# A change to a kernel

A Trainium2 kernel in raw Bass for eight cores. Each change is traced through the code before it is run; then its result is given, and at the end why.

## The inputs

From the reference program:

~~~python
D_MODEL = 1024
BATCH = 1
SEQ = 512
DEPTH = 1
N_META = 16
N_HEADS = 16
N_KV_HEADS = 4
HEAD_DIM = 64
Q_GROUP = N_HEADS // N_KV_HEADS
WINDOW = 128
BLOCK = 128
SSM_WIDTH = D_MODEL // 2
SSM_GROUP_CH = 16
SSM_GROUPS = SSM_WIDTH // SSM_GROUP_CH
SSM_STATE = 64
N_DIR = 2
DT_MIN = 1e-3
DT_MAX = 1e-1
D_FF = 2816
EPS = 1e-6
NEG = -1e30
ATTN_Q = N_HEADS * HEAD_DIM
ATTN_KV = N_KV_HEADS * HEAD_DIM
SPLITS = [ATTN_Q, ATTN_Q + ATTN_KV, ATTN_Q + 2 * ATTN_KV,
          ATTN_Q + 2 * ATTN_KV + SSM_WIDTH,
          ATTN_Q + 2 * ATTN_KV + SSM_WIDTH + D_MODEL]
IN_COLS = ATTN_Q + 2 * ATTN_KV + SSM_WIDTH + 2 * D_MODEL
kernel_name = "hybrid_s5_swa_macaron_encoder"
~~~

The reference program's inputs, by name, type and shape, before any split over the cores:

~~~text
x: float32 [1, 512, 1024]
meta_tokens: float32 [16, 1024]
ffn1_norm: float32 [1, 1024]
ffn1_w_gate: float32 [1, 1024, 2816]
ffn1_w_up: float32 [1, 1024, 2816]
ffn1_w_down: float32 [1, 2816, 1024]
mix_norm: float32 [1, 1024]
w_in: float32 [1, 1024, 4096]
ssm_lam_re: float32 [1, 2, 32, 64]
ssm_lam_im: float32 [1, 2, 32, 64]
ssm_log_dt: float32 [1, 2, 32]
ssm_b_re: float32 [1, 2, 32, 64, 16]
ssm_b_im: float32 [1, 2, 32, 64, 16]
ssm_c_re: float32 [1, 2, 32, 16, 64]
ssm_c_im: float32 [1, 2, 32, 16, 64]
ssm_d: float32 [1, 512]
ssm_w_glu: float32 [1, 512, 512]
attn_sink: float32 [1, 16]
w_branch_ssm: float32 [1, 512, 1024]
w_branch_attn: float32 [1, 1024, 1024]
w_out: float32 [1, 1024, 1024]
ffn2_norm: float32 [1, 1024]
ffn2_w_gate: float32 [1, 1024, 2816]
ffn2_w_up: float32 [1, 1024, 2816]
ffn2_w_down: float32 [1, 2816, 1024]
final_norm: float32 [1024]
~~~

## The kernel

This version passes the check below. Parts that the changes do not touch are left out, as marked.

~~~python
import math
from contextlib import ExitStack
import numpy as np
import concourse.bass as bass
from concourse import mybir
F32 = mybir.dt.float32
F32R = mybir.dt.float32r
ALU = mybir.AluOpType
ACT = mybir.ActivationFunctionType
AX = mybir.AxisListType
CORES = 8
P = 128
D = 1024
KD = D // P
SEQ, META = 512, 16
T = META + SEQ
OWN = SEQ // CORES
PAIR = 2 * OWN
FULL = T // P
REST = T - FULL * P
FF = 2816
KF = FF // P
FH = KF // 2
HALF = T // 2
EPS = 1e-6
# ... lines 26 to 31 stand in the diff
KS = SSM // P
GB = P // CH
CHUNK = 8
NCH = T // CHUNK
OCH = OWN // CHUNK
PCH = 72
COL_Q, COL_K, COL_V = 0, HEADS * DH, (HEADS + KVH) * DH
COL_U = (HEADS + 2 * KVH) * DH
# ... lines 40 to 47 left out
TILES = HEADS // 2
# ... lines 49 to 57 left out
C_K = C_U + 2
C_V = C_K + 1
# ... lines 60 to 71 left out
ACC_BANK = [2, 3, 3, 3, 3, 3, 3, 1, 2, 3, 0, 1, 2] + [j % 2 for j in range(UP2)] + [2, 3]
# ... lines 73 to 91 left out
    slot, before, last = [], [], {}
# ... lines 93 to 97 left out
        before.append(last.get(n, OPENED[n] if n in (S_HI, S_HI + 1, S_X) else None))
# ... lines 99 to 107 left out
class Chain:
    def __init__(self, eng, sem):
        self.eng, self.sem, self.n = eng, sem, 0
    def __call__(self, ins):
        self.n += 1
        ins.then_inc(self.sem, 1)
        self.eng.wait_ge(self.sem, self.n)
def after(eng, sem, n):
    if n > 0:
        eng.wait_ge(sem, n)
def build(nc, tokens, key_distance, ssm_mask, ffn1_norm, ffn1_w_gate, ffn1_w_up, ffn1_w_down, mix_norm, w_in,
# ... lines 119 to 121 left out
    with ExitStack() as ctx:
        def sb(name, shape, dt=F32, stack=ctx):
            return stack.enter_context(nc.sbuf_tensor(name, shape, dt))
        def sem(name):
            return ctx.enter_context(nc.semaphore(name))
        with ExitStack() as s0:
            xh = sb("xh", [P, KD, T], F32R, s0)
            xl = sb("xl", [P, KD, T], F32R, s0)
        x_area = sb("x_area", [P, 2 * KD * T - CW])
        x_slot = sb("x_slot", [P, CW])
        at = 0
        def over_x(*shape):
            nonlocal at
            n = int(np.prod(shape))
            part = x_area[:, at:at + n]
            at += n
            dims = "abcd"[:len(shape)]
            return part.rearrange(f"p ({' '.join(dims)}) -> p {' '.join(dims)}", **dict(zip(dims, shape)))
# ... lines 140 to 155 stand in the diff
        with ExitStack() as s0:
            wh = sb("wh", [P, 2, CW], F32R, s0)
        wh_slot = sb("wh_slot", [P, 2, CW])
        ident = sb("ident", [P, P])
        fold = sb("fold", [P, OWN])
        ones = sb("ones", [P, P])
        gains = sb("gains", [P, 4, KD])
# ... lines 163 to 169 stand in the diff
        negslope = sb("negslope", [P, TILES])
        negsink = sb("negsink", [P, TILES])
        prm = sb("prm", [P, PRM_ROWS, GROUPS])
        mask = sb("mask", [P, NCH])
        h_own = sb("h_own", [P, KD, OWN])
        sums = sb("sums", [P, 2 * GB * PCH])
# ... lines 176 to 181 stand in the diff
        PS = ctx.enter_context(nc.psum_tensor("PS", [P, 8, 512], F32))
        with ExitStack() as s1:
            hT = sb("hT", [P, KD, T], stack=s1)
            gh = sb("gh", [P, FH, T], F32R, s1)
            gl = sb("gl", [P, FH, T], F32R, s1)
            t1 = sb("t1", [P, 2, T], stack=s1)
            t2 = sb("t2", [P, 2, T], stack=s1)
# ... lines 189 to 193 left out
            cpw = sb("cpw", [P, 2, GROUPS, CHUNK], stack=s1)
# ... lines 195 to 203 left out
        dt_raw = kern_row[0:GROUPS, 3 * P:3 * P + 2]
        power_tmp = [kern_row[:, (4 + q) * P:(5 + q) * P] for q in (0, 1)]
        with ExitStack() as s2:
            scan_tmp = sb("scan_tmp", [P, 4, GB, NCH], stack=s2)
            ta, tb = scan_tmp[:, 0:2], scan_tmp[:, 2:4]
            uT = scan_tmp[:].rearrange("p q g k -> p (q g k)").rearrange("p (b s k) -> p b s k", b=KS, s=CHUNK)
            U = sb("U", [P, GROUPS, NCH], stack=s2)
            w1b = sb("w1b", [P, 2, 2, GB, P], stack=s2)
            cpb = sb("cpb", [P, 2, 2, GB, P], stack=s2)
            toep = sb("toep", [P, 2, GB, P], stack=s2)
            eb = sb("eb", [P, 2, 2, GB, PCH], stack=s2)
            decay = sb("decay", [P, 2, GB, NCH], stack=s2)
            sin_ = sb("sin_", [P, 2, 2, GB, NCH], stack=s2)
# ... lines 217 to 228 stand in the diff
            arg = sb("arg", [P, KS * OWN], stack=s2)
            z = sb("z", [P, KS * OWN], stack=s2)
            sig = sb("sig", [P, KS, OWN], stack=s2)
            ysf = sb("ysf", [P, KS, OWN], stack=s2)
            mg = sb("mg", [P, 2, 2, KD // 2, OWN], stack=s2)
            sqo = sb("sqo", [P, KD, OWN], stack=s2)
            yas = sb("yas", [P, KD, OWN], stack=s2)
            f1 = sb("f1", [P, 2, 2, OWN], stack=s2)
            ssq_o = sb("ssq_o", [P, OWN], stack=s2)
            var_o = sb("var_o", [P, 1], stack=s2)
            rstd_o = sb("rstd_o", [P, 1], stack=s2)
            sb("to_w1b", [P, 2 * GROUPS * NCH - 3664], stack=s2)
            more = sb("more", [P, MORE + 1, CW], stack=s2)
# ... lines 242 to 248 stand in the diff
        phase_dram = nc.dram_tensor("phase_kept", [KS, P, 2 * GB * PCH], F32, kind="Internal").ap()
        toep_dram = nc.dram_tensor("toep_kept", [KS, CHUNK, CH, GB, P], F32, kind="Internal").ap()
        u_dram = nc.dram_tensor("u_regroup", [KS, GB, CH, CHUNK, NCH], F32, kind="Internal").ap()
        x_loaded = [sem("x_loaded0"), sem("x_loaded1")]
        gain_loaded, const_loaded, lam_loaded = (sem(n) for n in ("gain_loaded", "const_loaded", "lam_loaded"))
        consts_made, lam_dt, lam_tr = sem("consts_made"), sem("lam_dt"), sem("lam_tr")
        act_small, act_small_done, powers_ready = sem("act_small"), sem("act_small_done"), sem("powers_ready")
        dve_chain, pool_chain = sem("dve_chain"), sem("pool_chain")
        w_loaded = [sem(f"w_loaded{slot}") for slot in range(N_SLOTS)]
        w_hi, w_lo, chunk_done = sem("w_hi"), sem("w_lo"), sem("chunk_done")
        half_loaded = sem("half_loaded")
        x_tr, x_copied = sem("x_tr"), sem("x_copied")
        norms = [{k: sem(f"{k}_{n}") for k in ("sq_ready", "xh_ready", "sum_ready", "xl_ready", "ssq_mm", "var_ready",
                                               "rcol_ready", "diag_ready", "bcast_mm", "rstd_ready")} for n in (0, 1)]
        gate_mm, gate_scaled, silu_done, up_scaled, gg_ready, gh_ready, gl_ready, down_added = (sem(n) for n in (
            "gate_mm", "gate_scaled", "silu_done", "up_scaled", "gg_ready", "gh_ready", "gl_ready", "down_added"))
        (ssm_in, ct_mm, ct_ev, bb_ready, w1t_ready, w1t_mm, w1_ev, phase_ready, kernels_ready, lag_mm, lag_ev,
         krow_mm, krow_ev, lag0_ready, w1_kept, cp_kept, phase_kept, toep_kept) = (sem(n) for n in (
            "ssm_in", "ct_mm", "ct_ev", "bb_ready", "w1t_ready", "w1t_mm", "w1_ev", "phase_ready", "kernels_ready",
            "lag_mm", "lag_ev", "krow_mm", "krow_ev", "lag0_ready", "w1_kept", "cp_kept", "phase_kept", "toep_kept"))
        u_mm, u_ready, k_mm, k_ready, v_ready = (sem(n) for n in ("u_mm", "u_ready", "k_mm", "k_ready", "v_ready"))
        u_out, u_in = ([sem(f"{n}{i}") for i in (0, 1)] for n in ("u_out", "u_in"))
        xo_ready, q_ready = sem("xo_ready"), sem("q_ready")
        w1_in, cp_in, toep_in, phase_in = ([sem(f"{n}{par}") for par in (0, 1)] for n in (
            "w1_in", "cp_in", "toep_in", "phase_in"))
        decay_ready = sem("decay_ready")
        (sin_mm, sin_ev, sx_ready, u_own_ready, y_mm, y_rows, y_turned, y_ev, gelu_arg, gelu_exp, z_ready, picks_made
         ) = (sem(n) for n in (
# ... lines 277 to 284 stand in the diff
               for n in (2, 3)]
        silu2, gg2 = sem("silu2"), sem("gg2")
        down2_half, bcast_o_mm, stored = sem("down2_half"), sem("bcast_o_mm"), sem("stored")
        block = ctx.enter_context(nc.Block())
        F, B = slice(0, STATE), slice(STATE, P)
        def tile(t):
            return slice(t * P, min((t + 1) * P, T))
        def x_bank(k):
            return k + 1 if k < KD - 1 else 2
        def pair_of(bank):
            return PS[:, bank:bank + 2, 0:HALF]
        def in_halves(row):
            return row.rearrange("p (a n) -> p a n", a=2)
        def ssm_banks(c):
            part = c % (FH + KD)
            if part >= FH:
                return [2, 3, 6, 7]
            first = 4 * (1 - (c // (FH + KD) * FH + part) % 2)
# ... lines 303 to 310 stand in the diff
            for s in (w1_kept, cp_kept, phase_kept):
                eng.wait_ge(s, 16 * KS)
            eng.wait_ge(toep_kept, 16 * CHUNK * KS)
# ... lines 314 to 323 left out
            return more[:, n - S_MORE] if n < S_KEYS else keys_slot[:]
        def hi(c):
            return wh[:, c % 2]
# ... lines 327 to 333 stand in the diff
        def _(sp):
            def weight_chunk(c, parts, first_half=None):
                if BEFORE[c] is not None:
                    sp.wait_ge(chunk_done, BEFORE[c] + 1)
                elif S_ADDED <= SLOT[c] < S_HI:
                    all_kept(sp)
                elif S_MORE <= SLOT[c] < S_SCAN:
                    sp.wait_ge(sin_mm, 2 * KS)
                elif S_SCAN <= SLOT[c] < S_KEYS:
                    sp.wait_ge(y_mm, KS)
                elif SLOT[c] == S_KEYS:
                    sp.wait_ge(pv_mm, TILES)
                if first_half is not None:
                    sp.dma_start(*first_half).then_inc(half_loaded, 16)
                for dst, src in parts:
# ... lines 349 to 355 stand in the diff
            for half in (0, 1):
                cols = slice(half * D // 2, (half + 1) * D // 2)
                sp.dma_start(x_nat[0:REST, FULL, cols], tokens[FULL * P:T, cols]).then_inc(x_loaded[half], 16)
                sp.dma_start(x_nat[:, 0:FULL, cols], tokens[0:FULL * P, cols].rearrange("(t p) n -> p t n", p=P)
# ... lines 360 to 410 left out
            for h, part in enumerate(HALVES):
                sp.wait_ge(own[1]["xn_ready"], h + 1)
                sp.dma_start(out.rearrange("k p n -> p k n")[:, part], xn[:, part]).then_inc(stored, 16)
            sp.wait_ge(stored, 32)
        @block.gpsimd
        def _(pool):
# ... lines 417 to 433 left out
            def powers(tab, re, im):
# ... lines 435 to 438 left out
                for w in (1, 2, 4):
                    o = [prm[:, q + w + 1:q + 2 * w + 1] for q in (tab, tab + 9)]
                    lo = [prm[:, q + 1:q + w + 1] for q in (tab, tab + 9)]
# ... lines 442 to 451 left out
            pool.memset(ones[:], 1.0)
# ... lines 453 to 458 left out
            for t in range(TILES):
                for b in (0, 1):
                    slope = float(np.float32(2.0 ** (-8.0 * (2 * t + b + 1) / HEADS)))
                    step(pool.memset(negslope[b * OWN:(b + 1) * OWN, t:t + 1], -slope))
            pool.wait_ge(lam_loaded, 48)
            pool.tensor_copy(lam_raw[:, 2], dt_raw.unsqueeze(2).to_broadcast([GROUPS, 2, STATE])
# ... lines 465 to 471 stand in the diff
                    for dr in (0, 1):
                        pool.dma_start(c_raw[:, ri, dr * STATE:(dr + 1) * STATE],
                                       c_par[0, dr].rearrange("g c p -> (g c) p")[i * P:(i + 1) * P, :]
                                       ).then_inc(ssm_in, 16)
                for ri, b_par in enumerate((ssm_b_re, ssm_b_im)):
# ... lines 477 to 480 left out
            for k in range(KD):
                pool.wait_ge(norms[0]["sq_ready"], k + 1)
                pool.wait_ge(norms[0]["sum_ready"], k + 1)
                pool.tensor_tensor(ssum, ssum, t1[:, k % 2], ALU.add).then_inc(norms[0]["sum_ready"], 1)
# ... lines 485 to 570 left out
            def output_kernels_in(i):
                after(pool, y_mm, i - 1)
# ... lines 573 to 575 left out
            pool.wait_ge(chunk_done, C_U)
# ... lines 577 to 579 left out
            input_kernel_in(0)
            phases_in(0)
            for s in u_in:
# ... lines 583 to 593 stand in the diff
            phases_in(3)
            spread_decay(3)
            output_kernels_in(2)
            output_kernels_in(3)
            for s in own:
                pool.wait_ge(s["var_ready"], 1)
                pool.tensor_tensor(rstd_o[:], var_o[:], expo[:], ALU.pow).then_inc(s["rstd_ready"], 1)
        @block.tensor
        def _(pe):
# ... lines 603 to 610 left out
            def stand(bank, c, t0, nk, x_hi, x_lo, ready=None, from_k=0, beside=None):
                for k in range(nk):
                    if ready is not None:
                        pe.wait_ge(ready, from_k + k + 1)
                    cols = slice((t0 + k) * P, (t0 + k + 1) * P)
# ... lines 616 to 637 left out
            def sum_squares(n):
                s = norms[n]
                pe.wait_ge(s["sum_ready"], KD + 1)
                for t in range(FULL + 1):
                    cols = tile(t)
# ... lines 643 to 699 left out
            def up_chunk(f):
# ... lines 701 to 741 left out
                stand(4 * b + 2, c, KD, KD, xh, xl, beside=beside).then_inc(chunk_done, 1)
            def down_chunk(half, m):
# ... lines 744 to 758 left out
                stand(down_bank(half, m), c, 0, FH, gh, gl, gl_ready if m == 0 else None, half * FH, beside
                      ).then_inc(chunk_done, 1)
# ... lines 761 to 780 left out
            for j in (0, 1):
                c = C_U + j
                chunk_ready(c)
                for t in (0, 1):
# ... lines 785 to 788 left out
                    stand(2 * bt, c, t * KD, KD, xh, xl, norms[1]["xl_ready"] if bt == 0 else None
                          ).then_inc(chunk_done if t else u_mm, 1)
# ... lines 791 to 795 left out
            chunk_ready(C_K)
            for a in (0, 1):
                pe.wait_ge(u_ready, a + 1)
# ... lines 799 to 809 stand in the diff
                if n == 1:
                    pe.wait_ge(q_ready, 1)
                turn(B_Q + n)
            def own_chunk(n, k):
                c = C_Q + 2 * n + k
                chunk_ready(c)
                if k == 0:
# ... lines 817 to 820 left out
                    after(pe, gates_ev, n - 2)
                stream(ACC_BANK[B_Q + n], c, lambda j: xo[:, 4 * k + j, :], 4, k == 0, k == 1).then_inc(chunk_done, 1)
# ... lines 823 to 848 left out
            def turn_y(n):
                pe.wait_ge(y_rows, n + 1)
                for t in range(CHUNK):
                    for h in (0, 1):
                        o = PS[h * OWN:(h + 1) * OWN, 5, n * P:(n + 1) * P].rearrange("p (r t k) -> p r t k", r=2, t=CHUNK)
                        ins = pe.matmul(o[:, :, t, :], y_row[:, n, t * 4 * CH:(t + 1) * 4 * CH], row_pick[:, h::2, :],
                                        start=True, stop=True)
                ins.then_inc(y_turned, 1)
            def scores(t):
                a, b, rp = t // 4, t // 2 % 2, t % 2
# ... lines 859 to 895 stand in the diff
            own_chunk(1, 0)
            turn_own(0)
            own_chunk(1, 1)
# ... lines 899 to 910 left out
            own_chunk(4, 0)
            own_chunk(4, 1)
            ssm_output(1)
# ... lines 914 to 925 stand in the diff
                    turn_y(1)
                if t < 2:
                    own_chunk(5, t)
                if t == 2:
                    turn_own(5)
                if t == TILES - 2:
# ... lines 932 to 934 left out
                    stream(ACC_BANK[B_GLU], C_GLU, lambda j: z[:, j * OWN:(j + 1) * OWN], KS, True, True
                           ).then_inc(chunk_done, 1)
# ... lines 937 to 939 left out
            pe.wait_ge(yas_ready, 1)
            pe.wait_ge(biased, TILES)
            for n in (0, 1):
                b = B_BA + n
                for a in (0, 1):
                    c = C_BA + 2 * n + a
                    chunk_ready(c)
                    stream(ACC_BANK[b], c, lambda j: yas[:, a * QG + j, :], QG, a == 0, a == 1).then_inc(chunk_done, 1)
# ... lines 948 to 950 left out
            for n in (0, 1):
                b = B_BS + n
                chunk_ready(C_BS + n)
                stream(ACC_BANK[b], C_BS + n, lambda j: ysf[:, j, :], KS, True, True).then_inc(chunk_done, 1)
# ... lines 955 to 957 left out
            for k in (0, 1):
                pe.wait_ge(mg_ready, k + 1)
                for n in (0, 1):
                    c = C_OUT + 2 * k + n
                    chunk_ready(c)
                    stream(ACC_BANK[B_OUT + n], c, lambda j: mg[:, k, 0, j, :], 4, k == 0, k == 1,
                           B_OUT if k == 1 and n == 1 else None).then_inc(chunk_done, 1)
# ... lines 965 to 972 left out
            for j in range(UP2):
                b = B_UP2 + j
                for k in (0, 1):
# ... lines 976 to 981 left out
                    stream(ACC_BANK[b], c, lambda i: xn[:, 4 * k + i, :], 4, k == 0, k == 1).then_inc(chunk_done, 1)
# ... lines 983 to 991 left out
            for j in range(KF // 2 - 1):
# ... lines 993 to 997 left out
                ins.then_inc(chunk_done, 1)
# ... lines 999 to 1008 left out
            down_part(last, 1, 1).then_inc(chunk_done, 1)
# ... lines 1010 to 1020 left out
        def _(act):
            def tn(k):
                return prm[:, k]
            def split_hi(c):
                after(act, chunk_done, c - 1)
                act.wait_ge(w_loaded[SLOT[c]], LOAD * FILLS[c])
                act.activation(hi(c)[:, 0:words(c)], raw(c)[:, 0:words(c)], ACT.Copy).then_inc(w_hi, 1)
            def evacuate(b):
                if b == B_DOWN2:
                    act.wait_ge(down2_half, 1)
                else:
                    act.wait_ge(chunk_done, BLOCK_END[b] + 1)
                after(act, tr_mm, b - 1)
                dst, src = ev[:, b % 2], PS[:, ACC_BANK[b], :]
                if b < B_GATE:
                    dst = dst.rearrange("p (r b d) -> p r b d", b=2, r=QG)
                    src = src.rearrange("p (b r d) -> p r b d", b=2, r=QG)
                act.activation(dst, src, ACT.Copy).then_inc(ev_ready, 1)
# ... lines 1039 to 1046 left out
            def rstd_out(n):
                act.wait_ge(norms[n]["bcast_mm"], 1)
                act.activation(rstd_b[:, 0:FULL * P], PS[:, 6, :], ACT.Copy)
                act.activation(rstd_b[:, FULL * P:T], PS[:, 7, 0:REST], ACT.Copy).then_inc(norms[n]["rstd_ready"], 1)
            def ssm_kernels(c, stages):
                banks = ssm_banks(c)
                for i, stage in ssm_slots(c):
# ... lines 1054 to 1060 left out
                    if stage == 4:
                        act.wait_ge(w1t_mm, i + 1)
                        after(act, toep_kept, 16 * CHUNK * i)
                        for ri in (0, 1):
                            act.activation(w1[:, ri].rearrange("p (a g) n -> p a (g n)", a=2),
                                           PS[:, banks[2 * ri]:banks[2 * ri] + 2, :], ACT.Copy).then_inc(w1_ev, 1)
                    if stage == 6:
# ... lines 1068 to 1072 left out
                        act.activation(lag0, PS[:, banks[1], 0:P], ACT.Copy).then_inc(lag_ev, 1)
# ... lines 1074 to 1089 left out
            def up_step(f):
# ... lines 1091 to 1093 left out
                if f == 0:
                    act.wait_ge(lam_tr, 1)
                    act.activation(prm[:, LR:LI + 1].rearrange("p q g -> p (q g)"), PS[:, 5, 0:2 * GROUPS], ACT.Copy)
                    act.activation(tn(DT), PS[:, 5, 2 * GROUPS:3 * GROUPS], ACT.Exp).then_inc(act_small_done, 1)
# ... lines 1098 to 1105 left out
                if f == FH:
                    act.wait_ge(chunk_done, c_down(0, KD - 1) + 1)
                act.activation(gh[:, f % FH, :], t2[:, b], ACT.Copy).then_inc(gh_ready, 1)
# ... lines 1109 to 1123 left out
            for k in range(KD):
# ... lines 1125 to 1127 left out
                if k == 3:
                    act.wait_ge(half_loaded, 16)
                    act.activation(hi(0)[:, 0:KD * P], raw(0)[:, 0:KD * P], ACT.Copy).then_inc(w_hi, 1)
                if k == 6:
                    act.wait_ge(w_loaded[SLOT[0]], LOAD)
                    act.activation(hi(0)[:, KD * P:CW], raw(0)[:, KD * P:CW], ACT.Copy).then_inc(w_hi, 1)
# ... lines 1134 to 1167 left out
            def state_inputs(i):
                after(act, sx_ready, i - 1)
                for ri, bank in ((0, 6), (1, 0)):
                    act.wait_ge(sin_mm, 2 * i + ri + 1)
                    def src(part):
                        return PS[part, bank:bank + 2, 0:4 * NCH].rearrange("p a (g k) -> p a g k", g=4)
                    def dst(part, cols):
                        return sin_[part, i % 2, ri, :, cols].rearrange("p (a g) k -> p a g k", a=2)
                    act.activation(dst(F, slice(0, NCH - OCH)), src(F)[:, :, :, OCH:NCH], ACT.Copy).then_inc(sin_ev, 1)
                    act.activation(dst(F, slice(NCH - OCH, NCH)), src(F)[:, :, :, 0:OCH], ACT.Copy).then_inc(sin_ev, 1)
                    act.activation(dst(B, slice(None, None, -1)), src(B), ACT.Copy).then_inc(sin_ev, 1)
            def queries(a):
                act.wait_ge(tr_mm, a + 1)
                act.activation(qT[:, a].rearrange("p r n -> p (r n)"), PS[:, 4, TR_COL[a]:TR_COL[a] + QG * OWN], ACT.Copy,
                               scale=DH ** -0.5).then_inc(q_ready, 1)
            def gates_out(n):
                act.wait_ge(tr_mm, B_GATE + n + 1)
                act.activation(gsig[:, 4 * n:4 * (n + 1), :].rearrange("p m n -> p (m n)"),
                               PS[:, TR_BANK[B_GATE + n], 0:4 * OWN], ACT.Copy).then_inc(gates_ev, 1)
            def y_out(n):
                act.wait_ge(y_mm, 2 * n + 2)
                act.wait_ge(picks_made, 1)
                for g in range(4):
                    ins = act.activation(y_row[:, n, :].rearrange("p (t g c) -> p g t c", t=CHUNK, g=4)[:, g],
                                         PS[:, Y_BANK[n], g * P:(g + 1) * P].rearrange("p (t c) -> p t c", t=CHUNK),
                                         ACT.Copy, scale=group_pick[:, g:g + 1])
                ins.then_inc(y_rows, 1)
            def exps(t):
                act.wait_ge(negm_ready, t + 1)
                row = sc[:, t % 3, :]
# ... lines 1198 to 1208 stand in the diff
            queries(0)
            evacuate(B_Q + 1)
            state_inputs(0)
# ... lines 1212 to 1225 left out
            act.activation(y1[:], PS[:, 5, 0:KS * OWN], ACT.Copy).then_inc(y_ev, 1)
            act.activation(arg[:], PS[:, 5, 0:KS * OWN], ACT.Square).then_inc(y_ev, 1)
            for t in range(TILES):
                if t + 1 < TILES:
                    exps(t + 1)
                if t == 2:
                    evacuate(B_GATE + 3)
                if t == 3:
# ... lines 1234 to 1240 stand in the diff
                if t == TILES - 1:
                    evacuate(B_GLU)
            act.wait_ge(pv_mm, TILES)
            act.activation(yas[:], PS[:, 4, :].rearrange("p (m n) -> p m n", m=KD), ACT.Copy).then_inc(yas_ready, 1)
# ... lines 1245 to 1249 left out
            for j in range(UP2):
                act.wait_ge(tr_mm, B_UP2 + j + 1)
                after(act, gg2, j - 1)
# ... lines 1253 to 1257 left out
        def _(ve):
            link = Chain(ve, dve_chain)
# ... lines 1260 to 1278 left out
            def norm_step(n, k):
# ... lines 1280 to 1282 left out
                if n == 1:
                    ve.wait_ge(s["sum_ready"], k + 1)
                    ve.tensor_tensor(ssum, ssum, sq, ALU.add).then_inc(s["sum_ready"], 1)
# ... lines 1286 to 1289 left out
            def token_var(n):
# ... lines 1291 to 1293 left out
                ve.tensor_scalar(var[0:REST, FULL:FULL + 1], PS[0:REST, 4, FULL:FULL + 1], 1.0 / D, EPS,
                                 ALU.mult, ALU.add).then_inc(s["var_ready"], 1)
# ... lines 1296 to 1390 left out
            def up_step(f):
# ... lines 1392 to 1406 left out
                ve.wait_ge(chunk_done, c + 1)
# ... lines 1408 to 1416 left out
            def down_step(half, m):
# ... lines 1418 to 1420 left out
                ve.wait_ge(chunk_done, c + 1)
# ... lines 1422 to 1429 left out
            for k in range(KD):
# ... lines 1431 to 1435 left out
                ve.tensor_copy(hT[:, k, 0:FULL * P], PS[:, x_bank(k), :]).then_inc(x_copied, 1)
# ... lines 1437 to 1466 left out
            def u_tile(bt):
                for h in (0, 1):
                    ins = ve.tensor_tensor(
                        uT[:, bt, :, h * (NCH // 2):(h + 1) * (NCH // 2)].rearrange("p s k -> p k s"),
                        PS[:, 2 * bt + h, 0:HALF].rearrange("p (k s) -> p k s", s=CHUNK),
                        rstd_b[:, h * HALF:(h + 1) * HALF].rearrange("p (k s) -> p k s", s=CHUNK), ALU.mult)
                ins.then_inc(u_ready, 1)
            ve.wait_ge(u_mm, 1)
            u_tile(0)
# ... lines 1476 to 1481 stand in the diff
            u_tile(3)
            split_lo(C_V)
            tt(xo[:], h_own[:], rstd_b[:, 0:OWN].unsqueeze(1).to_broadcast([P, KD, OWN]), ALU.mult)
            ve.tensor_tensor(xo[:], xo[:], gains[:, 1, :].unsqueeze(2).to_broadcast([P, KD, OWN]), ALU.mult
                             ).then_inc(xo_ready, 1)
            for a in (0, 1):
                if a:
                    ve.wait_ge(chunk_done, C_K + 1)
                else:
                    ve.wait_ge(k_mm, 1)
                ve.tensor_tensor(in_halves(kT[:, a]), pair_of(2 * a), in_halves(rstd_b[:]), ALU.mult
                                 ).then_inc(k_ready, 1)
            def scan(i):
# ... lines 1495 to 1508 left out
                link(ins)
                after(ve, y_mm, i - 1)
                for part, src in ((F, slice(0, OCH)), (B, slice(None, None, -1))):
                    ve.tensor_tensor(sx[part, par, 0], tu[part, 0, 0, :, src], tu[part, 0, 1, :, src], ALU.subtract)
                    ins = ve.scalar_tensor_tensor(out=sx[part, par, 1], in0=tu[part, 1, 0, :, src], scalar=-1.0,
                                                  in1=tu[part, 1, 1, :, src], op0=ALU.mult, op1=ALU.subtract)
                ins.then_inc(sx_ready, 1)
            for i in range(KS):
                scan(i)
                if i == 0:
                    ve.wait_ge(chunk_done, C_V + 1)
                    picks = ident[:].rearrange("p (q g k) -> p q g k", q=4, g=4)
# ... lines 1521 to 1533 stand in the diff
                                             in1=negsink[:, t:t + 1], op0=ALU.mult, op1=ALU.min))
                ve.tensor_tensor(sk[:, t:t + 1], negm[:, t:t + 1], negsink[:, t:t + 1], ALU.subtract
                                 ).then_inc(negm_ready, 1)
            def normalised(t):
                ve.wait_ge(exp_done, t + 1)
                tt(den[:, t:t + 1], rs[:, t:t + 1], sk[:, t:t + 1], ALU.add)
                link(ve.reciprocal(den[:, t:t + 1], den[:, t:t + 1]))
                ve.tensor_scalar(sc[:, t % 3], sc[:, t % 3], den[:, t:t + 1], None, ALU.mult).then_inc(p_ready, 1)
# ... lines 1542 to 1545 left out
            for t in range(TILES):
                normalised(t)
                if t + 2 < TILES:
                    maxima(t + 2)
                if t == 1:
                    ve.wait_ge(y_ev, 2)
                    link(ve.scalar_tensor_tensor(out=arg[:], in0=arg[:], scalar=1.0 / GELU_CUBIC, in1=y1[:], op0=ALU.add,
                                                 op1=ALU.mult))
                    ve.tensor_scalar(arg[:], arg[:], -EXP_RANGE / GELU_SCALE, None, ALU.max).then_inc(gelu_arg, 1)
                if t == 2:
                    ve.wait_ge(gelu_exp, 1)
# ... lines 1557 to 1565 stand in the diff
            for h in (0, 1):
                ve.wait_ge(tr_mm, B_BS + h + 1)
                ve.wait_ge(gates_sig, 1)
                link(ve.tensor_tensor(mg[:, h], gsig.rearrange("p (b m) n -> p b m n", b=2)[:, :, HALVES[h], :],
                                      PS[:, 6 + h, :].rearrange("p (b m n) -> p b m n", b=2, m=KD // 2), ALU.mult))
                ve.tensor_tensor(mg[:, h, 0], mg[:, h, 0], mg[:, h, 1], ALU.add).then_inc(mg_ready, 1)
            def own_gained(n, part):
                return ve.tensor_tensor(xn[:, part], h_own[:, part],
                                        gains[:, n + 2, part].unsqueeze(2).to_broadcast([P, part.stop - part.start, OWN]),
# ... lines 1575 to 1579 left out
            for h, part in enumerate(HALVES):
# ... lines 1581 to 1583 left out
                own_gained(0, part).then_inc(own[0]["xn_ready"], 1)
            link(ve.tensor_tensor(sqo[:], h_own[:], h_own[:], ALU.mult))
            ve.tensor_reduce(ssq_o[:], sqo[:].rearrange("p k n -> p n k"), AX.X, ALU.add).then_inc(own[0]["sq_ready"], 1)
# ... lines 1587 to 1592 left out
            def evacuate(j):
                b = B_UP2 + j
                ve.wait_ge(chunk_done, BLOCK_END[b] + 1)
# ... lines 1596 to 1603 left out
            for h, part in enumerate(HALVES):
# ... lines 1605 to 1608 left out
                ve.tensor_tensor(sqo[:, part], h_own[:, part], h_own[:, part], ALU.mult).then_inc(own[1]["sq_ready"], 1)
# ... lines 1610 to 1640 left out
    for core in range(CORES):
# ... lines 1642 to 1653 left out
~~~

## The check

Each version is built for the chip and then run in the instruction-level simulator with its race detector on. The run must end, and the outputs must be finite and agree with the reference within bounds. A version can fail by a data race, a semaphore race, a deadlock, NaN or inf, wrong values, a read of memory that it has not written, or a refusal by the build. The simulator fills memory that was never written with NaN and refuses most reads of bytes that still belong to an earlier tile.

## Change 1, to the kernel above

~~~diff
--- before.py
+++ after.py
@@ -26,6 +26,10 @@
 HALVES = [slice(0, KD // 2), slice(KD // 2, KD)]
 HEADS, KVH, DH, QG = 16, 4, 64, 4
 WINDOW = 128
+AHEAD = OWN + WINDOW
+BLOCKS = (T - WINDOW - AHEAD) // OWN + 1
+KEYS = AHEAD + BLOCKS * META + WINDOW
+KTILES = KEYS // P
 FAR = 3e32
 GROUPS, STATE, CH = 32, 64, 16
 SSM = GROUPS * CH
@@ -140,16 +144,15 @@
         ev = over_x(2, 512)
         qT = over_x(2, QG, OWN)
         gsig = over_x(2 * KD, OWN)
-        dist = over_x(T)
-        xn = dist[:, 0:KD * OWN].rearrange("p (k n) -> p k n", k=KD)
-        sc = over_x(3, T)
-        pt = over_x(2, FULL, P)
-        ptr_area = over_x(2, P)
-        ptr = ptr_area[0:REST]
-        y_row = pt.rearrange("p t j n -> p t (j n)")
+        dist_area = over_x(T)
+        dist = dist_area[:, 0:KEYS]
+        xn = dist_area[:, 0:KD * OWN].rearrange("p (k n) -> p k n", k=KD)
+        sc = over_x(3, KEYS)
+        y_row = over_x(2, 4 * P)
+        pt = y_row[:, :, 0:KEYS].rearrange("p t (j n) -> p t j n", n=P)
+        u_own = over_x(GROUPS, OCH)
         row_pick = over_x(4, OCH)
         group_pick = over_x(4)
-        u_own = ptr_area.rearrange("p t n -> p (t n)").rearrange("p (g k) -> p g k", g=GROUPS)
         with ExitStack() as s0:
             ring = sb("ring", [P, SLOTS, CW], stack=s0)
         ring_lo = sb("ring_lo", [P, SLOTS, CW], F32R)
@@ -163,7 +166,7 @@
         dskip = sb("dskip", [P, KS])
         own_group = sb("own_group", [P, GB, CH])
         rstd_b = sb("rstd_b", [P, T])
-        rcol = sb("rcol", [P, FULL + 1])
+        rcol = sb("rcol", [P, FULL + 3])
         var = sb("var", [P, FULL + 1])
         expo = sb("expo", [P, 1])
         first_copy = sb("first_copy", [P, 1])
@@ -176,6 +179,7 @@
         ssum, sq = sums[:, 0:T], sums[:, T:2 * T]
         phase = sums[:].rearrange("p (q g k) -> p q g k", q=2, g=GB)
         diag = sb("diag", [P, FULL + 1, P])
+        rk = diag[0:1, 0, :]
         raw_row = diag[:].rearrange("p t n -> p (t n)")
         c_raw = raw_row[:, 0:2 * P].rearrange("p (q n) -> p q n", q=2)
         b_raw = raw_row[:, 2 * P:4 * P].rearrange("p (q g c) -> p q g c", q=2, g=GB)
@@ -217,12 +221,15 @@
             tu = sb("tu", [P, 2, 2, GB, OCH], stack=s2)
             sx = sb("sx", [P, 2, 2, GB, OCH], stack=s2)
             kT = sb("kT", [P, 2, T], stack=s2)
-            vt = sb("vt", [P, FULL + 1, KVH * DH], stack=s2)
+            vt = sb("vt", [P, KTILES, KVH * DH], stack=s2)
             mx = sb("mx", [P, TILES], stack=s2)
             negm = sb("negm", [P, TILES], stack=s2)
             sk = sb("sk", [P, TILES], stack=s2)
             rs = sb("rs", [P, TILES], stack=s2)
             den = sb("den", [P, TILES], stack=s2)
+        with ExitStack() as s2:
+            sb("to_toep", [P, 4 * GB * NCH + GROUPS * NCH + 8 * GB * P], stack=s2)
+            xk = [sb(f"xk_{n}", [P, KD, P], F32R, s2) for n in ("hi", "lo")]
         xo = sums[:, 0:KD * OWN].rearrange("p (k n) -> p k n", k=KD)
         with ExitStack() as s2:
             y1 = sb("y1", [P, KS * OWN], stack=s2)
@@ -242,7 +249,6 @@
             ggs = sb("ggs", [P, KF, OWN], stack=s2)
             sb("to_kT", [P, 480], stack=s2)
             keys_slot = sb("keys_slot", [P, CW], stack=s2)
-            sb("to_end", [P, 328], stack=s2)
             added = sb("added", [P, ADDED, CW], stack=s2)
         w1_dram = nc.dram_tensor("w1_kept", [KS, P, 2 * GB * P], F32, kind="Internal").ap()
         cp_dram = nc.dram_tensor("cp_kept", [KS, P, 2 * GB * P], F32, kind="Internal").ap()
@@ -277,8 +283,8 @@
             "sin_mm", "sin_ev", "sx_ready", "u_own_ready", "y_mm", "y_rows", "y_turned", "y_ev", "gelu_arg", "gelu_exp",
             "z_ready", "picks_made"))
         ev_ready, tr_mm, gates_ev, gates_sig = sem("ev_ready"), sem("tr_mm"), sem("gates_ev"), sem("gates_sig")
-        (s_mm, biased, negm_ready, exp_done, p_ready, t_mm, pt_act, pt_dve, pv_mm, yas_ready, dist_in) = (
-            sem(n) for n in ("s_mm", "biased", "negm_ready", "exp_done", "p_ready", "t_mm", "pt_act", "pt_dve",
+        (s_mm, biased, negm_ready, exp_done, p_ready, t_mm, pt_act, xk_ready, rk_mm, rk_ready, pv_mm, yas_ready, dist_in) = (
+            sem(n) for n in ("s_mm", "biased", "negm_ready", "exp_done", "p_ready", "t_mm", "pt_act", "xk_ready", "rk_mm", "rk_ready",
                              "pv_mm", "yas_ready", "dist_in"))
         glu_sig, ysf_ready, mg_ready = (sem(n) for n in ("glu_sig", "ysf_ready", "mg_ready"))
         own = [{k: sem(f"own_{k}_{n}") for k in ("sq_ready", "ssq_mm", "var_ready", "rstd_ready", "xn_ready")}
@@ -303,8 +309,14 @@
             return [first, first + 1, first + 2, first + 3]
         def down_bank(half, m):
             return 4 * ((m + 1 + half) % 2)
-        def score_banks(t):
-            return 0 if t % 2 == 0 else 6
+        def score_bank(t):
+            return (0, 6, 1, 7)[t % 4]
+        def key_pieces(row):
+            blocks = row[..., AHEAD:AHEAD + BLOCKS * OWN].rearrange("p (b n) -> p b n", n=OWN)[:, :, 0:META]
+            return row[..., 0:AHEAD], blocks, row[..., T - WINDOW:T]
+        def of_keys(row):
+            blocks = row[..., AHEAD:KEYS - WINDOW].rearrange("p (b n) -> p b n", n=META)
+            return row[..., 0:AHEAD], blocks, row[..., KEYS - WINDOW:KEYS]
         def words(c):
             return FH * P if c < C_U and c % (FH + KD) >= FH else CW
         def all_kept(eng):
@@ -327,7 +339,9 @@
         def left(c):
             return ring_lo[:, SLOT[c]]
         def value_at(t):
-            return (4 + t // 2, t % 2 * KVH * DH) if t < FULL else (3, 0)
+            return (4 + t // 2, t % 2 * KVH * DH)
+        def value_rstd(t):
+            return rcol[:, (0, FULL + 1, FULL + 2)[t]:(1, FULL + 2, FULL + 3)[t]]
         def kview(w):
             return w.rearrange("(k p) n -> p k n", p=P)
         @block.sync
@@ -349,7 +363,8 @@
                     sp.dma_start(dst, src).then_inc(w_loaded[SLOT[c]], LOAD // len(parts))
                 if c == DIST_AFTER:
                     for b in (0, 1):
-                        sp.dma_start(dist[b * OWN:(b + 1) * OWN, :], key_distance).then_inc(dist_in, 16)
+                        for dst, src in zip(of_keys(dist[b * OWN:(b + 1) * OWN, :]), key_pieces(key_distance)):
+                            sp.dma_start(dst, src).then_inc(dist_in, 16)
             def cols_of(c, first, n, w, k0, nk, col):
                 return (raw(c)[:, first:first + nk * n].rearrange("p (k n) -> p k n", k=nk),
                         kview(w)[:, k0:k0 + nk, col:col + n])
@@ -465,7 +480,7 @@
                              ).then_inc(lam_dt, 1)
             def token_rstd(n):
                 pool.wait_ge(norms[n]["var_ready"], 1)
-                pool.tensor_tensor(rcol[:], var[:], expo[:].to_broadcast([P, FULL + 1]), ALU.pow
+                pool.tensor_tensor(rcol[:, 0:FULL + 1], var[:], expo[:].to_broadcast([P, FULL + 1]), ALU.pow
                                    ).then_inc(norms[n]["rcol_ready"], 1)
             def state_params(i):
                 for ri, c_par in enumerate((ssm_c_re, ssm_c_im)):
@@ -583,11 +598,11 @@
                 pool.wait_ge(s, 16 * CHUNK)
             input_kernel_in(1)
             phases_in(1)
+            pool.wait_ge(chunk_done, C_V + 1)
             output_kernels_in(0)
             input_kernel_in(2)
             output_kernels_in(1)
             input_kernel_in(3)
-            pool.wait_ge(chunk_done, C_V + 1)
             pool.tensor_copy(u_own, U[:, :, 0:OCH]).then_inc(u_own_ready, 1)
             phases_in(2)
             spread_decay(2)
@@ -799,11 +814,12 @@
                 stand(2 * a, C_K, a * KD, KD, xh, xl).then_inc(chunk_done if a else k_mm, 1)
             nv = KVH * DH
             def value_tile(t):
-                cols = tile(t)
                 bank, o = value_at(t)
+                back = slice(T - WINDOW, T)
+                of_hi, of_lo = ((xh[:, :, 0:P], xl[:, :, 0:P]), xk, (xh[:, :, back], xl[:, :, back]))[t]
                 for k in range(KD):
-                    for n, (xt, w) in enumerate(((xh, hi(C_V)), (xh, left(C_V)), (xl, hi(C_V)))):
-                        ins = pe.matmul(PS[0:cols.stop - cols.start, bank, o:o + nv], xt[:, k, cols],
+                    for n, (xt, w) in enumerate(((of_hi, hi(C_V)), (of_hi, left(C_V)), (of_lo, hi(C_V)))):
+                        ins = pe.matmul(PS[:, bank, o:o + nv], xt[:, k, :],
                                         w[:, k * nv:(k + 1) * nv], start=k == 0 and n == 0, stop=k == KD - 1 and n == 2)
                 return ins
             def turn_own(n):
@@ -859,37 +875,36 @@
                 part = slice(b * DH, (b + 1) * DH)
                 if t == 0:
                     pe.wait_ge(sin_ev, 6 * KS)
-                after(pe, biased, t - 1)
+                after(pe, biased, t - 3)
                 q = qT[part, a, 2 * rp:2 * rp + 2, :].rearrange("p r n -> p (r n)")
-                for h in (0, 1):
-                    ins = pe.matmul(PS[:, score_banks(t) + h, 0:HALF], q, kT[part, a, h * HALF:(h + 1) * HALF],
-                                    start=True, stop=True)
+                for dst, keys in zip(of_keys(PS[:, score_bank(t), 0:KEYS]), key_pieces(kT[part, a])):
+                    ins = pe.matmul(dst, q, keys, start=True, stop=True)
                 ins.then_inc(s_mm, 1)
             def turn_probs(t):
                 pe.wait_ge(p_ready, t + 1)
-                if t == 0:
-                    pe.wait_ge(y_ev, 2)
                 after(pe, pt_act, t)
-                after(pe, pt_dve, t)
-                for j in range(FULL):
-                    pe.transpose(PS[:, 2, tile(j)], sc[:, t % 3, tile(j)], ident[:])
-                pe.transpose(PS[0:REST, 5, 0:P], sc[:, t % 3, tile(FULL)], ident[:]).then_inc(t_mm, 1)
+                for j in range(KTILES):
+                    ins = pe.transpose(PS[:, 2, tile(j)], sc[:, t % 3, tile(j)], ident[:])
+                ins.then_inc(t_mm, 1)
             def values(t):
                 a, b, rp = t // 4, t // 2 % 2, t % 2
                 pe.wait_ge(pt_act, t + 1)
-                pe.wait_ge(pt_dve, t + 1)
                 o = PS[b * DH:(b + 1) * DH, 4, a * 256 + rp * P:a * 256 + (rp + 1) * P]
                 dims = slice((2 * a + b) * DH, (2 * a + b + 1) * DH)
-                for j in range(FULL):
-                    pe.matmul(o, vt[:, j, dims], pt[:, t % 2, j, :], start=j == 0, stop=False)
-                pe.matmul(o, vt[0:REST, FULL, dims], ptr[:, t % 2, :], start=False, stop=True).then_inc(pv_mm, 1)
+                for j in range(KTILES):
+                    ins = pe.matmul(o, vt[:, j, dims], pt[:, t % 2, j, :], start=j == 0, stop=j == KTILES - 1)
+                ins.then_inc(pv_mm, 1)
             pe.wait_ge(u_ready, KS)
             pe.wait_ge(k_ready, 1)
             chunk_ready(C_V)
             pe.wait_ge(k_ready, 2)
-            for t in range(FULL):
-                value_tile(t)
-            value_tile(FULL).then_inc(chunk_done, 1)
+            pe.wait_ge(xk_ready, 1)
+            for n, row in enumerate((rk, rstd_b[0:1, T - WINDOW:T])):
+                ins = pe.matmul(PS[:, 5, 256 + n:257 + n], row, ones[0:1, 0:1], start=True, stop=True)
+            ins.then_inc(rk_mm, 1)
+            for t in range(KTILES):
+                ins = value_tile(t)
+            ins.then_inc(chunk_done, 1)
             pe.wait_ge(xo_ready, 1)
             own_chunk(0, 0)
             own_chunk(0, 1)
@@ -914,12 +929,14 @@
             scores(0)
             scores(1)
             ssm_output(2)
+            scores(2)
+            scores(3)
             turn_y(0)
             turn_own(4)
             ssm_output(3)
             for t in range(TILES):
-                if t + 2 < TILES:
-                    scores(t + 2)
+                if t + 4 < TILES:
+                    scores(t + 4)
                 if t:
                     values(t - 1)
                 else:
@@ -1198,11 +1215,13 @@
                 act.activation(row, row, ACT.Exp, bias=negm[:, t:t + 1], accum_out=rs[:, t:t + 1])
                 act.activation(sk[:, t:t + 1], sk[:, t:t + 1], ACT.Exp).then_inc(exp_done, 1)
             def values_out():
+                act.wait_ge(rk_mm, 1)
+                act.activation(rcol[:, FULL + 1:FULL + 3], PS[:, 5, 256:258], ACT.Copy).then_inc(rk_ready, 1)
+                act.wait_ge(rk_ready, 1)
                 act.wait_ge(chunk_done, C_V + 1)
-                for t in range(FULL + 1):
-                    n = tile(t).stop - tile(t).start
+                for t in range(KTILES):
                     bank, o = value_at(t)
-                    ins = act.activation(vt[0:n, t, :], PS[0:n, bank, o:o + KVH * DH], ACT.Copy, scale=rcol[0:n, t:t + 1])
+                    ins = act.activation(vt[:, t, :], PS[:, bank, o:o + KVH * DH], ACT.Copy, scale=value_rstd(t))
                 ins.then_inc(v_ready, 1)
             values_out()
             evacuate(B_Q)
@@ -1234,7 +1253,7 @@
                     gates_out(3)
                 act.wait_ge(t_mm, t + 1)
                 after(act, pv_mm, t - 1)
-                act.activation(pt[:, t % 2].rearrange("p j n -> p (j n)"), PS[:, 2, :], ACT.Copy).then_inc(pt_act, 1)
+                act.activation(pt[:, t % 2].rearrange("p j n -> p (j n)"), PS[:, 2, 0:KEYS], ACT.Copy).then_inc(pt_act, 1)
                 if t == 1:
                     act.wait_ge(gelu_arg, 1)
                     act.activation(arg[:], arg[:], ACT.Exp, scale=-GELU_SCALE).then_inc(gelu_exp, 1)
@@ -1476,6 +1495,13 @@
             ve.wait_ge(chunk_done, C_U + 1)
             u_tile(1)
             split_lo(C_K)
+            for dst, src in zip(xk, (xh, xl)):
+                ve.tensor_copy(dst[:, :, 0:OWN], src[:, :, P:AHEAD])
+                blocks = src[:, :, AHEAD:AHEAD + BLOCKS * OWN].rearrange("p k (b n) -> p k b n", n=OWN)[:, :, :, 0:META]
+                ve.tensor_copy(dst[:, :, OWN:P].rearrange("p k (b n) -> p k b n", n=META), blocks)
+            ve.tensor_copy(rk[:, 0:OWN], rstd_b[0:1, P:AHEAD])
+            ve.tensor_copy(rk[:, OWN:P].rearrange("p (b n) -> p b n", n=META), key_pieces(rstd_b[0:1])[1]
+                           ).then_inc(xk_ready, 1)
             ve.wait_ge(u_mm, 2)
             u_tile(2)
             ve.wait_ge(chunk_done, C_U + 2)
@@ -1521,13 +1547,13 @@
                     ve.tensor_reduce(row_pick, picks.rearrange("p q g k -> p q k g"), AX.X, ALU.add)
                     ve.tensor_reduce(group_pick, picks.rearrange("p q g k -> p g q k"), AX.XY, ALU.add
                                      ).then_inc(picks_made, 1)
-            ve.wait_ge(dist_in, 32)
+            ve.wait_ge(dist_in, 96)
             link(ve.tensor_scalar(negsink[:], negsink[:], -1.0, None, ALU.mult))
             def maxima(t):
                 ve.wait_ge(s_mm, t + 1)
                 after(ve, t_mm, t - 2)
-                link(ve.scalar_tensor_tensor(out=in_halves(sc[:, t % 3]), in0=in_halves(dist), scalar=negslope[:, t:t + 1],
-                                             in1=pair_of(score_banks(t)), op0=ALU.mult, op1=ALU.add))
+                link(ve.scalar_tensor_tensor(out=sc[:, t % 3], in0=dist, scalar=negslope[:, t:t + 1],
+                                             in1=PS[:, score_bank(t), 0:KEYS], op0=ALU.mult, op1=ALU.add))
                 ve.sem_inc(biased, 1)
                 link(ve.tensor_reduce(mx[:, t:t + 1], sc[:, t % 3], AX.X, ALU.max))
                 link(ve.scalar_tensor_tensor(out=negm[:, t:t + 1], in0=mx[:, t:t + 1], scalar=-1.0,
@@ -1557,9 +1583,6 @@
                     ts(arg[:], arg[:], 1.0, ALU.add)
                     link(ve.reciprocal(arg[:], arg[:]))
                     ve.tensor_tensor(z[:], y1[:], arg[:], ALU.mult).then_inc(z_ready, 1)
-                ve.wait_ge(t_mm, t + 1)
-                after(ve, pv_mm, t - 1)
-                ve.tensor_copy(ptr[:, t % 2], PS[0:REST, 5, 0:P]).then_inc(pt_dve, 1)
             ve.wait_ge(glu_sig, 1)
             ve.tensor_tensor(by_time(ysf[:]), z[:].rearrange("p (b t k) -> p b t k", b=KS, t=CHUNK), sig[:].rearrange("p b (t k) -> p b t k", t=CHUNK), ALU.mult
                              ).then_inc(ysf_ready, 1)
~~~

### Trace

1. The diff in order:
- Constants: AHEAD = 192, BLOCKS = 208//64+1 = 4, KEYS = 192+64+128 = 384, KTILES = 3.
- `x_area`: `dist_area`, smaller `sc`, `y_row` now a base with `pt` inside it, `u_own` on its own, `ptr` gone.
- `rcol` gets 7 columns; `rk` is row 0 of `diag`.
- `vt` holds 3 tiles; `xk` is placed after `to_toep`; `to_end` goes, so `added` moves down 328 words.
- Semaphores `xk_ready`, `rk_mm`, `rk_ready` come; `pt_dve` goes.
- `score_bank` cycles 0,6,1,7; `key_pieces` and `of_keys` are new; value banks are 4 and 5.
- SP sends `dist` in six DMAs; Pool limits `rcol` and moves its C_V wait earlier.
- PE: value tiles, `rk` matmuls into bank 5, scores in three pieces and four ahead, three transposes.
- ACT: `values_out` reads bank 5 columns 256:258; `pt` is 384 wide.
- DVE: gathers `xk` and `rk`, waits `dist_in` 96, has single-bank maxima and no `ptr` copy.

2. Keys. `key_pieces` gives 0:192, blocks at 192, 256, 320, 384 (16 each), and 400:528. The view 192:448 lies inside T. With the 64 own tokens first, META would stand at 512-64c for core c: 512, 448, 384, 320, 256, 192, 128, 64. Each is in a piece, once. The window reaches 63+128 = 191 ahead and 528-128 = 400 behind. Assuming that rotated order, the selection covers every allowed key.

3. `x_area`, in words: `ev` 0:1024, `qT` :1536, `gsig` :2560, `dist_area` :3088, `sc` :4240, `y_row` :5264, `u_own` :5520, picks :5556. If CW is 2048 (not printed), the area is 6400. `xn` needs 512 of 528. Does anything overwrite `xh` or `xl` while values read them? `u_own` follows Pool's C_V wait and the picks follow DVE's `ve.wait_ge(chunk_done, C_V + 1)`. `dist` keeps its start at 2560 and its issue place. Closed for the printed writers.

4. `pt` aliases `y_row`. `turn_y(0)` precedes the loop and `turn_y(1)` is in the t = 0 branch. ACT writes `pt[:,0]` only after `t_mm` 1 and `pt[:,1]` after `t_mm` 2. The transposes come after both turns in PE order, and matmuls complete in program order. No pending `y_row` read remains.

5. `xk` placement. `to_toep` is 2112+2112+8192 = 12416 words, exactly the start of `toep`, which has 2048 words; the two `xk` tensors have 2×1024. `gl` held these bytes (10032:15840) in the first FFN and is finished by U time. Pool now waits for C_V before `output_kernels_in(0)`, so the `toep` DMA cannot overwrite `xk`. Could the moved wait form a cycle? The value work needs u, k, the chunk splits and `xk_ready`, none behind that Pool wait. It closes.

6. `keys_slot` and `added`. `kT` 1056 + `vt` 768 + five times 8 = 1864, under 2048, so `added` still starts beyond `den`. `keys_slot` now covers `mx` to `den` but waits `pv_mm` TILES, by which time the eighth `p_ready` has followed their last uses. `added` moves down by 328 into possible s1 bytes; its first fill waits `all_kept`. The s1 members at that offset are left out, so nothing further is claimed.

7. Distance loads. Each of two halves issues three DMAs with +16 each: 96, equal to the DVE wait. Shapes are [64,192], [64,4,16], [64,128] on both sides.

8. Scores. Trip 0 writes bank 0, 1 bank 6, 2 bank 1, 3 bank 7, after all `sin_ev`. Trip 4 reuses bank 0 with `biased` >= 1; trip 7 reuses bank 7 with `biased` >= 4. The three pieces use disjoint columns with `start=True`; the Trainium skill's PSUM page says this clears bits, not data. DVE's maxima reads one PSUM operand plus SBUF `dist`. `maxima(0)` depends only on `s_mm` 1, so `scores(4)` before `turn_y(1)` makes no cycle. Bank 1 for B_BA is protected by `pe.wait_ge(biased, TILES)`.

9. The removed `y_ev` wait protected transposes into bank 5. The new transposes use only bank 2, with `pt_act` t before trip t. ACT's bank 5 reads precede its first `pt_act`; `turn_probs(1)` and `values` wait for that count, so a later turn is behind those reads. The `pt_dve` wait goes together with the `ptr` consumer.

10. Value inputs. Hi and lo slices are [P,8,128]. `xk` columns 0:64 come from 128:192 and 64:128 from the four blocks, matching key tile 1. `rk` is gathered in the same order. `rk` of shape [1,128] against `ones[0:1,0:1]` gives [128,1]; the other row is `rstd_b[0:1, 400:528]`. `rcol` columns 0, 5, 6 serve tiles 0, 1, 2. `rcol[:,5:7]` is written by ACT and waited through `rk_ready` before its use as scale. Every byte has a writer.

11. Bank 5. PE runs `pe.matmul(PS[:, 5, 256 + n:257 + n], ...)` for n = 0,1, then `ins.then_inc(rk_mm, 1)`. ACT waits `rk_mm` 1 and reads `PS[:, 5, 256:258]`, then increments `rk_ready`. Which value tile shares that bank? `value_at(0)` = (4,0), `value_at(1)` = (4,256), `value_at(2)` = (5,0). Tile 2 writes bank 5, columns 0:256, on all 128 partitions.

12. Is tile 2 ordered after the ACT read? After the `rk_mm` increment PE goes directly into `for t in range(KTILES): ins = value_tile(t)`. `value_tile` contains no wait. Tiles 0 and 1 are 24 matmuls each, then the first matmul of tile 2 writes bank 5. The only wait on `rk_ready` is ACT's own. PE's earlier waits on u, k, the chunk and `xk_ready` precede the read. Those 48 matmuls are only distance in time. The path to `chunk_done` orders ACT's later value reads, not this small read before tile 2.

13. Do disjoint columns excuse it? The PSUM page of the Trainium skill says a different address in the same bank and quadrant still collides, and asks for protection by bank. The kernel follows this for queries: before the second turn into bank 4, PE waits `q_ready` 1, although `TR_COL` separates the columns. No such wait stands here, so an ACT read and a PE write in bank 5 have no order.

14. The weighing: indices, counts and aliases close, and no cycle appears. The open place is bank 5 between the `rcol` read and `value_tile(2)`. Values would usually be right because the read comes early, so an order-based detector should be what objects. A detector that looks only at bytes or real overlap would let it through, which leaves some chance of a pass. The forecast is a data race by PSUM bank conflict.

Verdict before the run: it fails with a data race (chance of passing: 34 in 100).

### Result

The version failed with a data race.

~~~text
PsumBankConflict: PSUM bank conflict (core 0): PE WRITE(PS) and the earlier Activation READ(PS) both use PSUM bank 5, partitions 0-31, and nothing orders them: the earlier instruction is Activation instruction #189 and engine PE is only synchronized with Activation instructions through #180.
Prior Instruction I-5931 : ACT Activation wait:S[rk_mm]>=1 out=[dt.float32@rcol_set+5:[[7, 128], [1, 2]]] in=[dt.float32@PS_set+2816:[[4096, 128], [1, 2]], 0, 1, 0] func=ActivationFunctionType.Copy  update:S[rk_ready]++1
Current Instruction I-4792 :  PE Matmult out=[dt.float32@PS_set+2560:[[4096, 128], [1, 256]]] in=[dt.float32r@wh_set+2048:[[4096, 128], [1, 256]], dt.float32r@xh_set+400:[[4224, 128], [1, 128]]] start_tensor_calc=True stop_tensor_calc=False tile_size=(128, 128) tile_position=(0, 0) 
~~~

## Trying a fix

Steps 11 to 13 already found this fault. The message's earlier access is the Activation copy I-5931 of `PS[:, 5, 256:258]` into `rcol` (offset 2816 = 5*512 + 256). The current one is PE matmul I-4792 at 2560 = 5*512, the first of `value_tile(2)`. PE knows Activation only through #180, the copy is #189, so PE needs `rk_ready` 1.

~~~diff
--- before.py
+++ after.py
@@ -904,4 +904,6 @@
             ins.then_inc(rk_mm, 1)
             for t in range(KTILES):
+                if t == KTILES - 1:
+                    pe.wait_ge(rk_ready, 1)
                 ins = value_tile(t)
             ins.then_inc(chunk_done, 1)
~~~

`rk_ready` rises once, on completion of the reading copy, so PE enters bank 5 only after it. That copy waits only for `rk_mm`, issued before the value tiles; tiles 0 and 1 stay in bank 4. A cycle would need a left-out ACT wait before `values_out` for something that stands behind the last value tile, such as `chunk_done` at `C_V + 1`, which is unlikely. No storage or count changes. The remaining risk is a hidden second fault, likeliest in the moved `added` area or the longer score lead. Chance of passing: 77 in 100.

The patched version passed the check.

The run confirms that waiting for `rk_ready` 1 before the last value tile removes the conflict and closes no cycle; the patched version was not run on a chip. The patch cures the fault. It keeps the whole change and gives up only the freedom of tile 2 to start before the small copy ends. The same wait directly before the value loop would also order it, holding tiles 0 and 1 as well. The forecast guessed at left-out ACT waits, as it said.

## Why change 1 failed

The deciding rule is bank exclusion, from the Trainium skill's PSUM page: two engines may not be in one bank and quadrant at once, whatever columns they touch. Before the change `values_out` read no value bank until `act.wait_ge(chunk_done, C_V + 1)`, a count that rose with the last value matmul, so none of its reads could meet a value write.

On a chip, an overlap of this read and write raises `PSUM_COLLISION` and can give wrong `rcol` values. The 48 matmuls make overlap unlikely but order nothing; not run.

The trace in hindsight. The forecast of the trace was right. Step 12 decided it, with steps 11 and 13 supplying the bank and the rule. Step 8 says too much with "`maxima(0)` depends only on `s_mm` 1": in DVE program order it also stands behind all four `scan(i)` calls and `ve.wait_ge(dist_in, 96)`. The passing run shows that these close no cycle with `scores(4)`.

The recounts hold: 12416 words before `xk`, 1864 words from `kT` to the end of `den`, 96 for `dist_in`, 48 matmuls before tile 2. Steps 2, 3, 6 and 8 leaned partly on left-out lines: the rotated token order, CW, the s1 tensors under `added`, and the bank index of B_BA. The partition stride of 4096 that the message gives for `wh_set`, a tensor of two slots of CW words, confirms CW = 2048.

The patched version keeps every part of the change, so in the simulator its aliases, key selection, earlier Pool wait and deeper score queue stand. The doubt in step 14, whether disjoint columns in one bank would be reported, is settled: they are.

To carry over. When a small PSUM result is parked in spare columns of a bank that later matmuls fill, check that the writing engine waits for the read, or that the read waits for all those writes, by bank and quadrant rather than by column.
